# A change to a kernel

A Trainium2 kernel in Tile. Each change is traced through the code before it is run; then its result is given, and at the end why.

## The inputs

From the reference program:

~~~python
D_MODEL = 2048
BATCH = 1
SEQ = 256
DEPTH = 1
N_META = 16
CHUNK = 64
MIX_WIDTH = D_MODEL
GLA_WIDTH = MIX_WIDTH // 2
POOL_WIDTH = MIX_WIDTH - GLA_WIDTH
GLA_HEADS = 4
GLA_DV = GLA_WIDTH // GLA_HEADS
GLA_DK = GLA_DV // 2
GLA_KW = GLA_HEADS * GLA_DK
GATE_RANK = 16
GATE_TAU = 16.0
POOL_WINDOWS = (2, 4, 8, 16)
POOL_GROUPS = len(POOL_WINDOWS)
POOL_GC = POOL_WIDTH // POOL_GROUPS
D_FF = 4 * D_MODEL
EPS = 1e-6
SPLIT_POINTS = (
    GLA_KW,
    2 * GLA_KW,
    2 * GLA_KW + GLA_WIDTH,
    2 * GLA_KW + 2 * GLA_WIDTH,
    2 * GLA_KW + 2 * GLA_WIDTH + GATE_RANK,
)
D_IN = 2 * GLA_KW + 2 * GLA_WIDTH + GATE_RANK + POOL_WIDTH
kernel_name = "hybrid_gla_multiscale_pool_meta"
_drawn_inputs = setup_inputs
def setup_inputs(seed: int = 0) -> dict:
    key = jax.random.key(seed)
    ks = jax.random.split(key, 16)
    f32 = jnp.float32
    nrm = lambda k, shape, s: jax.random.normal(k, shape, f32) * s
    return {
        "x": nrm(ks[0], (BATCH, SEQ, D_MODEL), 1.0),
        "meta_tokens": nrm(ks[1], (N_META, D_MODEL), 1.0),
        "norm1_w": 1.0 + nrm(ks[2], (DEPTH, D_MODEL), 0.02),
        "w_in": nrm(ks[3], (DEPTH, D_MODEL, D_IN), D_MODEL ** -0.5),
        "gate_w2": nrm(ks[4], (DEPTH, GATE_RANK, GLA_KW), GATE_RANK ** -0.5),
        "gate_b": nrm(ks[5], (DEPTH, GLA_KW), 0.1),
        "gla_norm_w": 1.0 + nrm(ks[6], (DEPTH, GLA_DV), 0.02),
        "pool_w": nrm(ks[7], (DEPTH, POOL_GROUPS, POOL_GC, POOL_GC), POOL_GC ** -0.5),
        "pool_scale": 1.0 + nrm(ks[8], (DEPTH, POOL_WIDTH), 0.1),
        "w_out": nrm(ks[9], (DEPTH, MIX_WIDTH, D_MODEL), MIX_WIDTH ** -0.5),
        "norm2_w": 1.0 + nrm(ks[10], (DEPTH, D_MODEL), 0.02),
        "mlp_w1": nrm(ks[11], (DEPTH, D_MODEL, D_FF), D_MODEL ** -0.5),
        "mlp_w2": nrm(ks[12], (DEPTH, D_FF, D_MODEL), D_FF ** -0.5),
        "final_norm_w": 1.0 + nrm(ks[13], (D_MODEL,), 0.02),
    }
def setup_inputs(seed=0):
    import zlib
    import numpy as np
    out = dict(_drawn_inputs(seed))
    spreads = {}
    factors = {'norm1_w': 3.012,
     'gate_b': 3.486,
     'gla_norm_w': 20.308,
     'norm2_w': 10.806,
     'final_norm_w': 21.343,
     'pool_scale': 3.202}
    for name, (base, spread) in spreads.items():
        noise = np.random.default_rng([zlib.crc32(name.encode()), seed]).standard_normal(out[name].shape)
        drawn = base * np.exp(spread * noise) if base else spread * noise
        out[name] = __import__('jax').numpy.asarray(drawn.astype(out[name].dtype))
    for name, factor in factors.items():
        out[name] = (out[name] * factor).astype(out[name].dtype)
    return out
~~~

## The kernel

This version passes the check below.

~~~python
from contextlib import ExitStack
import concourse.bass as bass
import concourse.tile as tile
from concourse import mybir
from concourse._compat import with_exitstack
F32 = mybir.dt.float32
F32R = mybir.dt.float32r
I32 = mybir.dt.int32
AF = mybir.ActivationFunctionType
ALU = mybir.AluOpType
PSUM = bass.MemoryType.PSUM
P = 128
D = 2048
KD = D // P
S = 256
NT = S // P
META = 16
L = META + S
H = 4
DK = 128
DV = 256
RANK = 16
FF = 4 * D
GROUPS = 8
EPS = 1e-6
MAGIC = 0x5F3759DF
C_TRI, C_AFH, C_AFT, C_AFM, C_ID, C_ONE, C_MASK = 0, 128, 192, 320, 336, 464, 592
N_TRI, N_CONST = 336, 720
@with_exitstack
def hybrid_gla_pool_kernel(
    ctx: ExitStack,
    tc: tile.TileContext,
    wts: bass.AP,
    xT: bass.AP,
    x: bass.AP,
    meta: bass.AP,
    w_glr: bass.AP,
    gate_w2: bass.AP,
    rows: bass.AP,
    cols: bass.AP,
    pool_w: bass.AP,
    const: bass.AP,
    out: bass.AP,
):
    nc = tc.nc
    act, dve, pe = nc.scalar, nc.vector, nc.tensor
    cp = ctx.enter_context(tc.tile_pool(name="cp", bufs=1))
    big = ctx.enter_context(tc.tile_pool(name="big", bufs=1))
    mp = ctx.enter_context(tc.tile_pool(name="mp", bufs=4))
    rawp = ctx.enter_context(tc.tile_pool(name="rawp", bufs=3))
    hip = ctx.enter_context(tc.tile_pool(name="hip", bufs=4))
    lop = ctx.enter_context(tc.tile_pool(name="lop", bufs=4))
    accp = ctx.enter_context(tc.tile_pool(name="accp", bufs=4, space=PSUM))
    gpp = ctx.enter_context(tc.tile_pool(name="gpp", bufs=4, space=PSUM))
    gt = ctx.enter_context(tc.tile_pool(name="gt", bufs=4))
    gstack = ctx.enter_context(ExitStack())
    gq = gstack.enter_context(tc.tile_pool(name="gq", bufs=1))
    def acc():
        return accp.tile([P, 512], F32, tag="acc", name="acc")
    def gp():
        return gpp.tile([P, 512], F32, tag="gp", name="gp")
    def split(raw, hi, lo):
        act.copy(out=hi, in_=raw)
        dve.tensor_tensor(out=lo, in0=raw, in1=hi.bitcast(F32), op=ALU.subtract)
    side = []
    def idle():
        pass
    def run_side(n=1):
        for _ in range(min(n, len(side))):
            side.pop(0)()
    def raw_chunk(ci, parts=1):
        raw = rawp.tile([P, 2048], F32, tag="raw", name="raw")
        n = 2048 // parts
        for i in range(parts):
            nc.sync.dma_start(out=raw[:, i * n : (i + 1) * n], in_=wts[ci, :, i * n : (i + 1) * n])
        return raw
    def halves(raw):
        res = []
        for hf in range(2):
            hi = hip.tile([P, 1024], F32R, tag="hi", name="hi")
            lo = lop.tile([P, 1024], F32R, tag="lo", name="lo")
            split(raw[:, hf * 1024 : (hf + 1) * 1024], hi, lo)
            res.append((hi, lo))
        return res
    cst = cp.tile([P, N_CONST], F32, name="cst")
    ident = cst[:, C_ID : C_ID + P]
    col = cp.tile([P, 24], F32, name="col")
    n2, psc = col[:, 0:16], col[:, 16:24]
    one = cp.tile([P, 1], F32, name="one")
    dve.memset(one, 1.0)
    warm = cp.tile([P, 512], mybir.dt.bfloat16, name="warm")
    dve.memset(warm, 1.0)
    ps = gp()
    for _ in range(9):
        pe.matmul(ps, warm[:, :P], warm, start=True, stop=True)
    warm = cp.tile([P, 1], F32, name="warm1")
    act.activation(warm, one, AF.Exp)
    u_hi = big.tile([P, KD, L], F32R, tag="u_hi", name="u_hi")
    u_lo = big.tile([P, KD, L], F32R, tag="u_lo", name="u_lo")
    def load_x(k0, n):
        st = mp.tile([P, 4, L + 1], F32, tag="m", name="xTs")
        nc.sync.dma_start(out=st[:, :n], in_=xT[:, k0 : k0 + n, :])
        return st
    def make_u(k, st):
        w = st[:, L : L + 1]
        act.activation(u_hi[:, k, :], st[:, :L], AF.Copy, scale=w)
        dve.scalar_tensor_tensor(
            out=u_lo[:, k, :], in0=st[:, :L], scalar=w,
            in1=u_hi[:, k, :].bitcast(F32), op0=ALU.mult, op1=ALU.subtract,
        )
    early = gq.tile([P, 768], F32, tag="gw0", name="early")
    glr_raw, gb = early[:, 512:], early[:, :512]
    g2 = gq.tile([48, 512], F32, tag="gw1", name="g2")
    gnw = gq.tile([P, DV], F32, name="gnw")
    def rsqrt(dst, ssq, n, parts, w):
        v = cp.tile([P, w], F32, tag="rs_v", name="rs_v", bufs=2)[:parts]
        a = cp.tile([P, w], F32, tag="rs_a", name="rs_a", bufs=2)[:parts]
        dve.tensor_scalar(out=v, in0=ssq, scalar1=1.0 / n, scalar2=EPS, op0=ALU.mult, op1=ALU.add)
        dve.tensor_scalar(
            out=dst.bitcast(I32), in0=v.bitcast(I32), scalar1=-0.5, scalar2=float(MAGIC),
            op0=ALU.mult, op1=ALU.add,
        )
        for _ in range(3):
            dve.tensor_tensor(out=a, in0=v, in1=dst, op=ALU.mult)
            dve.scalar_tensor_tensor(out=a, in0=a, scalar=-0.5, in1=dst, op0=ALU.mult, op1=ALU.mult)
            dve.scalar_tensor_tensor(out=dst, in0=a, scalar=1.5, in1=dst, op0=ALU.add, op1=ALU.mult)
    ssq1 = cp.tile([P, 3], F32, name="ssq1")
    dve.memset(ssq1, 1.0)
    rstd = cp.tile([P, 3], F32, name="rstd")
    rbc = cp.tile([P, L], F32, name="rbc")
    def rms1():
        for t in range(3):
            n = P if t < 2 else META
            xn = mp.tile([P, D], F32, tag="m", name="xn")
            nc.sync.dma_start(out=xn[:n], in_=x[:, t, :] if t < 2 else meta)
            act.activation(xn[:n], xn[:n], AF.Square, accum_out=ssq1[:n, t : t + 1])
    def rms1_end():
        rsqrt(rstd, ssq1, D, P, 3)
    def rms1_rows():
        ps = gp()
        for t in range(3):
            n = P if t < 2 else META
            o = META + t * P if t < 2 else 0
            dg = gt.tile([P, P], F32, tag="sm", name="dg")
            dve.tensor_scalar(
                out=dg[:n, :n], in0=ident[:n, :n], scalar1=rstd[:n, t : t + 1], scalar2=None, op0=ALU.mult
            )
            pe.matmul(ps[:, o : o + n], cst[:n, C_ONE : C_ONE + P], dg[:n, :n], start=True, stop=True)
        dve.tensor_copy(out=rbc, in_=ps[:, :L])
    def ws_strip(raws, lo_t, side=None):
        n = L - lo_t
        ps = [acc(), acc()]
        for c, raw in enumerate(raws):
            if callable(raw):
                raw = raw()
            for hf, (hi, lo) in enumerate(halves(raw)):
                for j in range(4):
                    k = c * 8 + hf * 4 + j
                    for m in range(2):
                        o = ps[m][:, :n]
                        cs = slice(j * 256 + m * P, j * 256 + (m + 1) * P)
                        pe.matmul(o, hi[:, cs], u_hi[:, k, lo_t:L], start=k == 0, stop=False)
                        pe.matmul(o, hi[:, cs], u_lo[:, k, lo_t:L], start=False, stop=False)
                        pe.matmul(o, lo[:, cs], u_hi[:, k, lo_t:L], start=False, stop=k == KD - 1)
                run_side()
        return [p[:, :n] for p in ps]
    def as_chunk(ps, ci, a_hi, a_lo, off, ks, k0, first, last):
        hs = halves(raw_chunk(ci))
        for j in range(4):
            hi, lo = hs[j // 2]
            cs = slice((j % 2) * 512, (j % 2 + 1) * 512)
            k = k0 + j
            for t in range(NT):
                ts = slice(off + t * P, off + (t + 1) * P)
                st, sp = first and j == 0, last and j == 3
                pe.matmul(ps[t], a_hi[:, k, ts], hi[:, cs], start=st, stop=False)
                pe.matmul(ps[t], a_hi[:, k, ts], lo[:, cs], start=False, stop=False)
                pe.matmul(ps[t], a_lo[:, k, ts], hi[:, cs], start=False, stop=sp)
            if j % 2:
                run_side()
    kp = [acc() for _ in range(H)]
    for c in range(4):
        raw = rawp.tile([P, 2048], F32, tag="raw", name="raw")
        xs = {}
        if c == 0:
            steps = ((0, 1), (1, 1), (2, 2))
        else:
            steps = ((0, 4),)
        for o, n in steps:
            st = load_x(4 * c + o, n)
            for j in range(n):
                xs[o + j] = st[:, j]
            nc.sync.dma_start(
                out=raw[:, o * 512 : (o + n) * 512], in_=wts[c, :, o * 512 : (o + n) * 512]
            )
        w = []
        for hf in range(2):
            hi = hip.tile([P, 1024], F32R, tag="hi", name="hi")
            lo = lop.tile([P, 1024], F32R, tag="lo", name="lo")
            for j in (2 * hf, 2 * hf + 1):
                make_u(4 * c + j, xs[j])
                cs = slice((j % 2) * 512, (j % 2 + 1) * 512)
                split(raw[:, j * 512 : (j + 1) * 512], hi[:, cs], lo[:, cs])
            w.append((hi, lo))
        for jj in ((0,), (1,), (2, 3)) if c == 0 else ((0, 1), (2, 3)) if c < 3 else ((0, 1, 2, 3),):
            for m in range(H):
                for j in jj:
                    k = 4 * c + j
                    hi, lo = w[j // 2]
                    o = kp[m][:, :L]
                    cs = slice((j % 2) * 512 + m * P, (j % 2) * 512 + (m + 1) * P)
                    pe.matmul(o, hi[:, cs], u_hi[:, k, :], start=k == 0, stop=False)
                    pe.matmul(o, hi[:, cs], u_lo[:, k, :], start=False, stop=False)
                    pe.matmul(o, lo[:, cs], u_hi[:, k, :], start=False, stop=k == KD - 1)
    ci = 4
    nc.sync.dma_start(out=glr_raw, in_=w_glr)
    nc.sync.dma_start(out=cst, in_=const)
    nc.sync.dma_start(out=col, in_=cols)
    nc.sync.dma_start(out=g2, in_=gate_w2)
    nc.sync.dma_start(out=gb, in_=rows[:, 0:512].partition_broadcast(P))
    nc.sync.dma_start(out=gnw, in_=rows[:, 512:768].partition_broadcast(P))
    kT = [gq.tile([P, L], F32, name=f"kT{h}") for h in range(H)]
    for m in range(H):
        if m % 2:
            dve.tensor_copy(out=kT[m], in_=kp[m][:, :L])
        else:
            act.copy(out=kT[m], in_=kp[m][:, :L])
    def norm_k():
        for m in range(H):
            dve.tensor_tensor(out=kT[m], in0=kT[m], in1=rbc, op=ALU.mult)
    def norm_k_late():
        rms1_rows()
        norm_k()
    cr = gq.tile([P, N_TRI], F32R, name="cr")
    act.copy(out=cr, in_=cst[:, :N_TRI])
    side += [rms1, idle, idle, rms1_end, idle, norm_k_late]
    def ws_next(lo_t=0):
        nonlocal ci
        a, b = ci, ci + 1
        ci += 2
        return ws_strip([lambda: raw_chunk(a), lambda: raw_chunk(b)], lo_t)
    gl = gq.tile([P, KD, 48], F32R, tag="vn2", name="gl")
    glr_v = glr_raw.rearrange("p (k c) -> p k c", c=RANK)
    dve.memset(gl.bitcast(F32), 0.0)
    act.copy(out=gl[:, :, 0:16], in_=glr_v)
    dve.tensor_tensor(
        out=gl[:, :, 32:48], in0=glr_v, in1=gl[:, :, 0:16].bitcast(F32), op=ALU.subtract
    )
    ps = acc()
    for k in range(KD):
        pe.matmul(ps[:48, :L], gl[:, k, :], u_hi[:, k, :], start=k == 0, stop=False)
        pe.matmul(ps[:48, :L], gl[:, k, :], u_lo[:, k, :], start=False, stop=k == KD - 1)
    glrT = gq.tile([48, L], F32, name="glrT")
    act.copy(out=glrT, in_=ps[:48, :L])
    lgs = []
    def log_gates():
        lg, l_hi, l_lo = (mp.tile([P, 3, 512], d, tag="m", name="lg") for d in (F32, F32R, F32R))
        lgs.extend((l_hi, l_lo))
        g = mp.tile([P, 3, 512], F32, tag="m", name="g")
        dve.memset(g[:, 2], 0.0)
        for t in (2, 0, 1):
            n = P if t < 2 else META
            o = META + t * P if t < 2 else 0
            ps = gp()
            pe.matmul(ps[:n], glrT[:, o : o + n], g2, start=True, stop=True)
            dve.scalar_tensor_tensor(
                out=g[:n, t], in0=ps[:n], scalar=rstd[:n, t : t + 1], in1=gb[:n], op0=ALU.mult, op1=ALU.add
            )
        act.activation(lg, g, AF.Abs)
        act.activation(lg, lg, AF.Exp, scale=-1.0)
        act.activation(lg, lg, AF.Ln, bias=1.0)
        dve.scalar_tensor_tensor(out=lg, in0=g, scalar=0.0, in1=lg, op0=ALU.min, op1=ALU.subtract)
        split(lg, l_hi, l_lo)
    eG = [gq.tile([P, S], F32, name=f"eG{h}") for h in range(H)]
    ki = [gq.tile([P, S], F32, name=f"ki{h}") for h in range(H)]
    ke = [gq.tile([P, L], F32, name=f"ke{h}") for h in range(H)]
    ken = [gq.tile([P, 2 * DK], F32, name=f"ken{h}") for h in range(H)]
    dtot = gq.tile([P, H], F32, name="dtot")
    def gates(h, t):
        hs = slice(h * DK, (h + 1) * DK)
        ps = gp()
        if t < 2:
            n = 320 if t == 0 else 192
            r = cr[:, C_TRI : C_TRI + n]
            for i in range(2):
                pe.matmul(ps[:, :n], lgs[i][:, t, hs], r, start=i == 0, stop=i == 1)
            ts = slice(t * P, (t + 1) * P)
            act.activation(eG[h][:, ts], ps[:, 0:128], AF.Exp)
            act.activation(ki[h][:, ts], ps[:, 0:128], AF.Exp, scale=-1.0)
            act.activation(ke[h][:, 144 + 64 * t : 208 + 64 * t], ps[:, 128:192], AF.Exp)
            if t == 0:
                act.activation(ke[h][:, 16:144], ps[:, 192:320], AF.Exp)
        else:
            r = cr[:META, C_AFM : C_AFM + META]
            for i in range(2):
                pe.matmul(ps[:, :META], lgs[i][:META, 2, hs], r, start=i == 0, stop=i == 1)
            act.activation(ke[h][:, :META], ps[:, :META], AF.Exp)
            dve.tensor_tensor(out=ki[h], in0=kT[h][:, META:], in1=ki[h], op=ALU.mult)
            dve.tensor_tensor(out=ke[h][:, :144], in0=kT[h][:, :144], in1=ke[h][:, :144], op=ALU.mult)
            kv = ke[h][:, 144:].rearrange("p (t c) -> p t c", t=2)
            dve.tensor_tensor(
                out=kv, in0=kT[h][:, META:].rearrange("p (t c) -> p t c", t=2)[:, :, :64], in1=kv, op=ALU.mult
            )
            dve.tensor_tensor(
                out=dtot[:, h : h + 1], in0=eG[h][:, 63:64], in1=eG[h][:, 127:128], op=ALU.mult
            )
    def k_natural(h):
        ps = gp()
        pe.transpose(ps[:, :P], ke[h][:, META : META + P], ident)
        pe.transpose(ps[:META, P : 2 * P], ke[h][:, :META], ident)
        act.copy(out=ken[h][:, :P], in_=ps[:, :P])
        act.copy(out=ken[h][:META, P : 2 * P], in_=ps[:META, P : 2 * P])
    side += [log_gates, idle, idle]
    for h in range(H):
        for t in range(3):
            side.append(lambda h=h, t=t: gates(h, t))
    for h in range(H):
        side.append(lambda h=h: k_natural(h))
    vn = [gq.tile([P if t < 2 else META, H * DV], F32, tag=f"vn{t}", name=f"vn{t}") for t in range(3)]
    def values(i, p):
        vT = gt.tile([P, 544], F32, tag="tmp", name="vT")
        for m in range(2):
            dve.tensor_copy(out=vT[:, m * L : (m + 1) * L], in_=p[m])
        def back():
            for t in range(3):
                n = P if t < 2 else META
                o = META + t * P if t < 2 else 0
                ps = gp()
                for m in range(2):
                    pe.transpose(ps[:n, m * P : (m + 1) * P], vT[:, m * L + o : m * L + o + n], ident)
                act.activation(
                    vn[t][:, i * 256 : (i + 1) * 256], ps[:n, :256], AF.Copy, scale=rstd[:n, t : t + 1]
                )
        side.insert(0, back)
    for i in range(4):
        values(i, ws_next())
    qd = [gq.tile([P, S], F32, name=f"qd{h}") for h in range(H)]
    qi = [gq.tile([P, S], F32, name=f"qi{h}") for h in range(H)]
    st = mp.tile([P, H, 2, DV], F32, tag="m", name="st")
    sc = [gq.tile([P, S], F32, name=f"sc{h}") for h in range(H)]
    gw = [gq.tile([P, H * DV], F32, tag=f"gw{t}", name=f"gw{t}") for t in range(2)]
    ssqo = cp.tile([P, 2 * H], F32, name="ssqo")
    rso = cp.tile([P, 2 * H], F32, name="rso")
    def evac_q(h, p):
        dve.tensor_tensor(out=qd[h], in0=p, in1=rbc[:, META:], op=ALU.mult)
        dve.scalar_tensor_tensor(
            out=qd[h], in0=qd[h], scalar=float(DK) ** -0.5, in1=eG[h], op0=ALU.mult, op1=ALU.mult
        )
        qv, iv = (q[h].rearrange("p (t c) -> p t c", t=2) for q in (qd, qi))
        act.copy(out=iv[:, :, :64], in_=qv[:, :, :64])
        for t in range(2):
            dve.tensor_scalar(
                out=iv[:, t, 64:], in0=qv[:, t, 64:], scalar1=eG[h][:, t * P + 63 : t * P + 64],
                scalar2=None, op0=ALU.mult,
            )
    def states(h):
        vs = slice(h * DV, (h + 1) * DV)
        ps = gp()
        pe.matmul(ps[:, :DV], ken[h][:META, P : 2 * P], vn[2][:, vs], start=True, stop=True)
        act.copy(out=st[:, h, 0], in_=ps[:, :DV])
        ps = gp()
        pe.matmul(ps[:, :DV], ken[h][:, :P], vn[0][:, vs], start=True, stop=True)
        dve.scalar_tensor_tensor(
            out=st[:, h, 1], in0=st[:, h, 0], scalar=dtot[:, h : h + 1],
            in1=ps[:, :DV], op0=ALU.mult, op1=ALU.add,
        )
    def scores(h):
        ps = gp()
        dve.memset(sc[h], 0.0)
        for t in range(2):
            ts = slice(t * P, (t + 1) * P)
            pe.matmul(ps[:, ts], ki[h][:, ts], qd[h][:, ts], start=True, stop=True)
            pe.matmul(
                ps[:64, 256 + 64 * t : 320 + 64 * t], ke[h][:, 144 + 64 * t : 208 + 64 * t],
                qd[h][:, t * P + 64 : (t + 1) * P], start=True, stop=True,
            )
        for t in range(2):
            ts = slice(t * P, (t + 1) * P)
            dve.copy_predicated(
                out=sc[h][:, ts], mask=cst[:, C_MASK : C_MASK + P].bitcast(I32), data=ps[:, ts]
            )
        act.copy(
            out=sc[h][:64].rearrange("p (t c) -> p t c", t=2)[:, :, 64:],
            in_=ps[:64, 256:384].rearrange("p (t c) -> p t c", t=2),
        )
    def output(h, t):
        vs = slice(h * DV, (h + 1) * DV)
        ts = slice(t * P, (t + 1) * P)
        ps = gp()
        pe.matmul(ps[:, :DV], qi[h][:, ts], st[:, h, t], start=True, stop=False)
        pe.matmul(ps[:, :DV], sc[h][:, ts], vn[t][:, vs], start=False, stop=True)
        i = t * H + h
        junk = gt.tile([P, 544], F32, tag="tmp", name="junk")[:, :DV]
        act.activation(junk, ps[:, :DV], AF.Square, accum_out=ssqo[:, i : i + 1])
        dve.tensor_tensor(out=gw[t][:, vs], in0=ps[:, :DV], in1=gw[t][:, vs], op=ALU.mult)
    def evac_r(s, ps):
        for t in range(2):
            g = gw[t][:, s * 512 : (s + 1) * 512]
            act.activation(g, ps[t], AF.Silu, scale=rstd[:, t : t + 1])
            for h in range(2):
                dve.tensor_tensor(
                    out=g[:, h * DV : (h + 1) * DV], in0=g[:, h * DV : (h + 1) * DV], in1=gnw, op=ALU.mult
                )
    for i in range(2):
        p = ws_next(META)
        for m in range(2):
            evac_q(2 * i + m, p[m])
            side.append(lambda h=2 * i + m: states(h))
            side.append(lambda h=2 * i + m: scores(h))
    def evac_hl(hi, lo, ps):
        act.copy(out=hi, in_=ps)
        dve.tensor_tensor(out=lo, in0=ps, in1=hi.bitcast(F32), op=ALU.subtract)
    for s in range(2):
        rp = [acc(), acc()]
        for c in range(4):
            as_chunk(rp, ci, u_hi, u_lo, META, 4, 4 * c, c == 0, c == 3)
            ci += 1
        evac_r(s, rp)
        for h in (2 * s, 2 * s + 1):
            for t in range(2):
                side.append(lambda h=h, t=t: output(h, t))
    mg = []
    def gla_norm(t):
        rsqrt(rso[:, t * H : (t + 1) * H], ssqo[:, t * H : (t + 1) * H], DV, P, H)
        for h in range(H):
            vs = slice(h * DV, (h + 1) * DV)
            dve.tensor_scalar(
                out=gw[t][:, vs], in0=gw[t][:, vs], scalar1=rso[:, t * H + h : t * H + h + 1],
                scalar2=None, op0=ALU.mult,
            )
    def gla_T(t, b):
        if not mg:
            mg.append(mp.tile([P, 8, S], F32R, tag="m", name="mg_hi"))
            mg.append(mp.tile([P, 8, S], F32R, tag="m", name="mg_lo"))
        ps = gp()
        for j in range(4):
            k = b * 4 + j
            pe.transpose(ps[:, j * P : (j + 1) * P], gw[t][:, k * P : (k + 1) * P], ident)
        pv = ps.rearrange("p (j c) -> p j c", c=P)
        ts = slice(t * P, (t + 1) * P)
        evac_hl(mg[0][:, 4 * b : 4 * b + 4, ts], mg[1][:, 4 * b : 4 * b + 4, ts], pv)
    for t in range(2):
        side.append(lambda t=t: gla_norm(t))
        for b in range(2):
            side.append(lambda t=t, b=b: gla_T(t, b))
    mo = []
    def pooling(g, p):
        pu = gt.tile([P, 2, L], F32, tag="tmp", name="pu")
        for m in range(2):
            dve.tensor_tensor(out=pu[:, m], in0=p[m], in1=rbc, op=ALU.mult)
        pw = gt.tile([P, 2, 256], F32, tag="pw", name="pw", bufs=2)
        nc.sync.dma_start(out=pw, in_=pool_w[:, g])
        def rest():
            cur, lo = pu, 0
            for i in range(g + 1):
                w = 1 << i
                nxt = gt.tile([P, 2, L], F32, tag="tmp", name="win")
                lo += w
                dve.tensor_tensor(
                    out=nxt[:, :, lo:], in0=cur[:, :, lo:], in1=cur[:, :, lo - w : L - w], op=ALU.add
                )
                cur = nxt
            y = gt.tile([P, 2, L], F32, tag="tmp", name="y")[:, :, META:]
            dve.scalar_tensor_tensor(
                out=y, in0=cur[:, :, META:], scalar=1.0 / (2 << g), in1=pu[:, :, META:],
                op0=ALU.mult, op1=ALU.subtract,
            )
            wh = gt.tile([P, 4, 256], F32R, tag="wh", name="wh", bufs=1)
            wl = gt.tile([P, 4, 256], F32R, tag="wl", name="wl", bufs=1)
            split(pw, wh[:, :2], wl[:, :2])
            split(y, wh[:, 2:], wl[:, 2:])
            if not mo:
                mo.append(mp.tile([P, 8, S], F32R, tag="m", name="mo_hi"))
                mo.append(mp.tile([P, 8, S], F32R, tag="m", name="mo_lo"))
            for m in range(2):
                ps = gp()
                for k in range(2):
                    ms = slice(m * P, (m + 1) * P)
                    pe.matmul(ps[:, :S], wh[:, k, ms], wh[:, 2 + k], start=k == 0, stop=False)
                    pe.matmul(ps[:, :S], wh[:, k, ms], wl[:, 2 + k], start=False, stop=False)
                    pe.matmul(ps[:, :S], wl[:, k, ms], wh[:, 2 + k], start=False, stop=k == 1)
                c = 2 * g + m
                act.activation(mo[0][:, c], ps[:, :S], AF.Copy, scale=psc[:, c : c + 1])
                dve.scalar_tensor_tensor(
                    out=mo[1][:, c], in0=ps[:, :S], scalar=psc[:, c : c + 1],
                    in1=mo[0][:, c].bitcast(F32), op0=ALU.mult, op1=ALU.subtract,
                )
        return rest
    for g in range(4):
        p = ws_next()
        if g == 3:
            while side:
                side.pop(0)()
        side.append(pooling(g, p))
    gstack.close()
    lp = ctx.enter_context(tc.tile_pool(name="lp", bufs=1))
    zt = ctx.enter_context(tc.tile_pool(name="zt", bufs=3))
    h = lp.tile([P, NT, D], F32, name="h")
    for t in range(NT):
        nc.sync.dma_start(out=h[:, t, :], in_=x[:, t, :])
    fw = lp.tile([P, D], F32, name="fw")
    nc.gpsimd.dma_start(out=fw, in_=rows[:, 768 : 768 + D].partition_broadcast(P))
    dve.tensor_scalar(out=fw, in0=fw, scalar1=-1.0 / 8192.0, scalar2=None, op0=ALU.mult)
    ssq2 = cp.tile([P, NT, 4], F32, name="ssq2")
    rs2 = cp.tile([P, NT], F32, name="rs2")
    tot = cp.tile([P, NT], F32, name="tot")
    ssq3 = cp.tile([P, NT, 5], F32, name="ssq3")
    rs3 = cp.tile([P, NT], F32, name="rs3")
    u2_hi = big.tile([P, KD, S], F32R, tag="u_hi", name="u2_hi")
    u2_lo = big.tile([P, KD, S], F32R, tag="u_lo", name="u2_lo")
    def add_h(p, t, a, b, ssq=None):
        hs = h[:, t, a:b]
        dve.tensor_tensor(out=hs, in0=p, in1=hs, op=ALU.add)
        if ssq is not None:
            junk = zt.tile([P, 512], F32, tag="r", name="junk2")[:, : b - a]
            act.activation(junk, hs, AF.Square, accum_out=ssq)
    def turn4(src):
        ps = gp()
        for j in range(4):
            pe.transpose(ps[:, j * P : (j + 1) * P], src[:, j * P : (j + 1) * P], ident)
        return ps
    def make_u2(s, t):
        ps = turn4(h[:, t, s * 512 : (s + 1) * 512])
        ts = slice(t * P, (t + 1) * P)
        for j in range(4):
            k = 4 * s + j
            pj = ps[:, j * P : (j + 1) * P]
            act.activation(u2_hi[:, k, ts], pj, AF.Copy, scale=n2[:, k : k + 1])
            dve.scalar_tensor_tensor(
                out=u2_lo[:, k, ts], in0=pj, scalar=n2[:, k : k + 1],
                in1=u2_hi[:, k, ts].bitcast(F32), op0=ALU.mult, op1=ALU.subtract,
            )
    wo = {}
    for src, s in (("g", 0), ("g", 1), ("o", 0), ("o", 1), ("g", 2), ("o", 2), ("g", 3), ("o", 3)):
        if src == "g":
            wo[s] = [acc(), acc()]
        a = mg if src == "g" else mo
        for c in range(2):
            as_chunk(wo[s], ci, a[0], a[1], 0, 4, 4 * c, src == "g" and c == 0, src == "o" and c == 1)
            ci += 1
        if src == "o":
            for t in range(NT):
                add_h(wo[s][t], t, s * 512, (s + 1) * 512, ssq2[:, t, s : s + 1])
            for t in range(NT):
                side.append(lambda s=s, t=t: make_u2(s, t))
    for t in range(NT):
        dve.tensor_reduce(out=tot[:, t : t + 1], in_=ssq2[:, t, :], axis=mybir.AxisListType.X, op=ALU.add)
    rsqrt(rs2, tot, D, P, NT)
    dve.tensor_tensor(out=rs2, in0=rs2, in1=rs2, op=ALU.mult)
    rz = {}
    def mlp1(g):
        nonlocal ci
        z_hi = mp.tile([P, 8, S], F32R, tag="m", name="z_hi")
        z_lo = mp.tile([P, 8, S], F32R, tag="m", name="z_lo")
        rz[g] = (z_hi, z_lo)
        for s in range(2):
            ps = [acc(), acc()]
            for c in range(4):
                as_chunk(ps, ci, u2_hi, u2_lo, 0, 4, 4 * c, c == 0, c == 3)
                ci += 1
            for t in range(NT):
                r = zt.tile([P, 512], F32, tag="r", name="r")
                act.activation(r, ps[t], AF.Relu, scale=rs2[:, t : t + 1])
                q = zt.tile([P, 512], F32, tag="q", name="q")
                dve.scalar_tensor_tensor(
                    out=q, in0=ps[t], scalar=0.0, in1=r, op0=ALU.max, op1=ALU.mult
                )
                def back(s=s, t=t, q=q):
                    pv = turn4(q).rearrange("p (j c) -> p j c", c=P)
                    ts = slice(t * P, (t + 1) * P)
                    evac_hl(z_hi[:, 4 * s : 4 * s + 4, ts], z_lo[:, 4 * s : 4 * s + 4, ts], pv)
                side.append(back)
    def mlp2(g):
        nonlocal ci
        z_hi, z_lo = rz.pop(g)
        for s in range(4):
            ps = [acc(), acc()]
            for c in range(2):
                as_chunk(ps, ci, z_hi, z_lo, 0, 4, 4 * c, c == 0, c == 1)
                ci += 1
            for t in range(NT):
                add_h(ps[t], t, s * 512, (s + 1) * 512)
    mlp1(0)
    for g in range(1, GROUPS):
        mlp1(g)
        mlp2(g - 1)
    z_hi, z_lo = rz.pop(GROUPS - 1)
    e_hi = big.tile([P, KD, S], F32R, tag="u_hi", name="e_hi").rearrange("p k c -> p (k c)")
    e_lo = big.tile([P, KD, S], F32R, tag="u_lo", name="e_lo").rearrange("p k c -> p (k c)")
    def finish(t, n):
        dve.tensor_reduce(out=tot[:, t : t + 1], in_=ssq3[:, t, :n], axis=mybir.AxisListType.X, op=ALU.add)
        v, a, y = (cp.tile([P, 1], F32, name=f"fin{i}{t}") for i in range(3))
        dve.tensor_scalar(out=v, in0=tot[:, t : t + 1], scalar1=1.0 / D, scalar2=EPS, op0=ALU.mult, op1=ALU.add)
        dve.tensor_scalar(
            out=y.bitcast(I32), in0=v.bitcast(I32), scalar1=-0.5, scalar2=float(MAGIC), op0=ALU.mult, op1=ALU.add
        )
        f = 3.0
        for i in range(3):
            dve.scalar_tensor_tensor(out=a, in0=y, scalar=v, in1=y, op0=ALU.mult, op1=ALU.mult)
            o = y if i < 2 else rs3[:, t : t + 1]
            dve.scalar_tensor_tensor(out=o, in0=a, scalar=-f, in1=y, op0=ALU.add, op1=ALU.mult)
            f = 12.0 if i == 0 else 768.0
        for s in range(4):
            hs = h[:, t, s * 512 : (s + 1) * 512]
            if s % 2:
                act.activation(hs, hs, AF.Copy, scale=rs3[:, t : t + 1])
            else:
                dve.tensor_scalar(out=hs, in0=hs, scalar1=rs3[:, t : t + 1], scalar2=None, op0=ALU.mult)
            nc.sync.dma_start(out=out[t * P : (t + 1) * P, s * 512 : (s + 1) * 512], in_=hs)
    tail = []
    for s in range(4):
        ws = []
        for c in range(2):
            raw = raw_chunk(ci)
            ci += 1
            if s == 2:
                for hf in range(2):
                    o = c * 2048 + hf * 1024
                    hi, lo = e_hi[:, o : o + 1024], e_lo[:, o : o + 1024]
                    split(raw[:, hf * 1024 : (hf + 1) * 1024], hi, lo)
                    ws.append((hi, lo))
            else:
                ws += halves(raw)
        tail.append(ws)
        todo = ((0, (s,)), (1, (s,))) if s < 2 else () if s == 2 else ((0, (2, 3)), (1, (2, 3)))
        for t, strips in todo:
            for q in strips:
                parts = 2 if (t, q) == (1, 3) else 1
                w = 512 // parts
                for i in range(parts):
                    ps = acc()
                    for k in range(8):
                        hi, lo = tail[q][k // 2]
                        cs = slice((k % 2) * 512 + i * w, (k % 2) * 512 + (i + 1) * w)
                        ts = slice(t * P, (t + 1) * P)
                        pe.matmul(ps[:, :w], z_hi[:, k, ts], hi[:, cs], start=k == 0, stop=False)
                        pe.matmul(ps[:, :w], z_hi[:, k, ts], lo[:, cs], start=False, stop=False)
                        pe.matmul(ps[:, :w], z_lo[:, k, ts], hi[:, cs], start=False, stop=k == 7)
                    a = q * 512 + i * w
                    add_h(ps[:, :w], t, a, a + w, ssq3[:, t, q + i : q + i + 1])
                    dve.tensor_tensor(
                        out=h[:, t, a : a + w], in0=h[:, t, a : a + w], in1=fw[:, a : a + w], op=ALU.mult
                    )
            if s == 3:
                finish(t, 4 + t)
def _weights(np, w_in, w_out, w1, w2):
    def ws(a):
        n = a.shape[1] // 256
        b = a.reshape(2, 8, P, n, 256).transpose(3, 0, 2, 1, 4)
        return b.reshape(n * 2, P, 2048)
    def st(a):
        c, n = a.shape[0] // 512, a.shape[1] // 512
        b = a.reshape(c, 4, P, n, 512).transpose(3, 0, 2, 1, 4)
        return b.reshape(n, c, P, 2048)
    parts = [st(w_in[:, 512:1024]).reshape(-1, P, 2048), ws(w_in[:, 1024:2048]), ws(w_in[:, 0:512])]
    parts.append(st(w_in[:, 2048:3072]).reshape(-1, P, 2048))
    parts.append(ws(w_in[:, 3088:4112]))
    o = st(w_out)
    for s, half in ((0, 0), (1, 0), (0, 1), (1, 1), (2, 0), (2, 1), (3, 0), (3, 1)):
        parts.append(o[s, 2 * half : 2 * half + 2])
    a, b = st(w1), st(w2)
    def m1(g):
        parts.append(a[2 * g : 2 * g + 2].reshape(-1, P, 2048))
    def m2(g):
        parts.append(b[:, 2 * g : 2 * g + 2].reshape(-1, P, 2048))
    m1(0)
    for g in range(1, GROUPS):
        m1(g)
        m2(g - 1)
    m2(GROUPS - 1)
    return np.concatenate(parts, axis=0)
def _constants(np):
    c = np.zeros((P, N_CONST), np.float32)
    i = np.arange(P)
    same = (i[:, None] // 64) == (i[None, :] // 64)
    upto = same & (i[:, None] <= i[None, :])
    c[:, C_ID : C_ID + P] = np.eye(P)
    c[:, C_TRI : C_TRI + P] = upto / 16.0
    c[:, C_AFH : C_AFH + 64] = (same & (i[:, None] > i[None, :]))[:, :64] / 16.0
    c[:, C_AFT : C_AFT + P] = (i[:, None] > i[None, :]) / 16.0
    c[:, C_ONE : C_ONE + P] = 1.0
    c[:, C_MASK : C_MASK + P] = upto
    j = np.arange(META)
    c[:META, C_AFM : C_AFM + META] = (j[:, None] > j[None, :]) / 16.0
    return c
def kernel(**inputs):
    import numpy as np
    import concourse.bacc as bacc
    from concourse.bass_utils import run_bass_kernel_spmd
    f = {n: np.asarray(a) for n, a in inputs.items()}
    x, meta = f["x"][0], f["meta_tokens"]
    w_in = f["w_in"][0]
    seq = np.concatenate([meta, x], axis=0)
    g2 = np.zeros((48, 512), np.float32)
    g2[0:16] = f["gate_w2"][0]
    g2[32:48] = f["gate_w2"][0]
    arrays = {
        "wts": _weights(np, w_in, f["w_out"][0], f["mlp_w1"][0], f["mlp_w2"][0]),
        "xT": np.concatenate([seq, f["norm1_w"]], axis=0).T.reshape(KD, P, L + 1).transpose(1, 0, 2),
        "x": x.reshape(NT, P, D).transpose(1, 0, 2),
        "meta": meta,
        "w_glr": w_in[:, 3072:3088].reshape(KD, P, RANK).transpose(1, 0, 2).reshape(P, KD * RANK),
        "gate_w2": g2,
        "rows": np.concatenate([f["gate_b"][0], f["gla_norm_w"][0], f["final_norm_w"]])[None, :],
        "cols": np.concatenate(
            [f["norm2_w"][0].reshape(KD, P).T,
             f["pool_scale"][0].reshape(8, P).T], axis=1),
        "pool_w": f["pool_w"][0].reshape(4, 2, P, 256).transpose(2, 0, 1, 3),
        "const": _constants(np),
    }
    arrays = {f"in_{n}": np.ascontiguousarray(a) for n, a in arrays.items()}
    nc = bacc.Bacc("TRN2", target_bir_lowering=False, num_devices=1)
    args = [
        nc.dram_tensor(n, a.shape, mybir.dt.from_np(a.dtype), kind="ExternalInput").ap()
        for n, a in arrays.items()
    ]
    args.append(nc.dram_tensor("out_0", (S, D), F32, kind="ExternalOutput").ap())
    with tile.TileContext(nc) as tc:
        hybrid_gla_pool_kernel(tc, *args)
    r = run_bass_kernel_spmd(nc, [arrays], core_ids=[0])
    return np.asarray(r.results[0]["out_0"]).reshape(1, S, D)
~~~

## The check

Each version is built for the chip and then run in the instruction-level simulator with its race detector on. The run must end, and the outputs must be finite and agree with the reference within bounds. A version can fail by a data race, a semaphore race, a deadlock, NaN or inf, wrong values, a read of memory that it has not written, or a refusal by the build. The simulator fills memory that was never written with NaN and refuses most reads of bytes that still belong to an earlier tile. Tile gives a tile its slot at its first write; tiles of one tag take their slots in the order in which the code first writes them, while other ready work may be reordered; a deadlock over slots is found when the kernel is built.

## Change 1, to the kernel above

~~~diff
--- before.py
+++ after.py
@@ -128,12 +128,13 @@
     dve.memset(ssq1, 1.0)
     rstd = cp.tile([P, 3], F32, name="rstd")
     rbc = cp.tile([P, L], F32, name="rbc")
-    def rms1():
-        for t in range(3):
-            n = P if t < 2 else META
-            xn = mp.tile([P, D], F32, tag="m", name="xn")
-            nc.sync.dma_start(out=xn[:n], in_=x[:, t, :] if t < 2 else meta)
-            act.activation(xn[:n], xn[:n], AF.Square, accum_out=ssq1[:n, t : t + 1])
+    xn = {}
+    def rms1_load(t):
+        xn[t] = mp.tile([P, D], F32, tag="m", name="xn")
+        nc.sync.dma_start(out=xn[t] if t < 2 else xn[t][:META], in_=x[:, t, :] if t < 2 else meta)
+    def rms1_sum(t):
+        v = xn[t] if t < 2 else xn[t][:META]
+        act.activation(v, v, AF.Square, accum_out=ssq1[: P if t < 2 else META, t : t + 1])
     def rms1_end():
         rsqrt(rstd, ssq1, D, P, 3)
     def rms1_rows():
@@ -233,7 +234,13 @@
         norm_k()
     cr = gq.tile([P, N_TRI], F32R, name="cr")
     act.copy(out=cr, in_=cst[:, :N_TRI])
-    side += [rms1, idle, idle, rms1_end, idle, norm_k_late]
+    for t in range(3):
+        side.append(lambda t=t: rms1_sum(t))
+    side += [idle, rms1_end, idle, norm_k_late]
+    def first_loads():
+        for t in range(3):
+            rms1_load(t)
+    side.insert(0, first_loads)
     def ws_next(lo_t=0):
         nonlocal ci
         a, b = ci, ci + 1
@@ -312,8 +319,8 @@
         act.copy(out=ken[h][:META, P : 2 * P], in_=ps[:META, P : 2 * P])
     side += [log_gates, idle, idle]
     for h in range(H):
-        for t in range(3):
-            side.append(lambda h=h, t=t: gates(h, t))
+        for t in range(2):
+            side.append(lambda h=h, t=t: [gates(h, i) for i in ((0,), (1, 2))[t]])
     for h in range(H):
         side.append(lambda h=h: k_natural(h))
     vn = [gq.tile([P if t < 2 else META, H * DV], F32, tag=f"vn{t}", name=f"vn{t}") for t in range(3)]
@@ -331,7 +338,7 @@
                 act.activation(
                     vn[t][:, i * 256 : (i + 1) * 256], ps[:n, :256], AF.Copy, scale=rstd[:n, t : t + 1]
                 )
-        side.insert(0, back)
+        side.insert(side.index(norm_k_late) + 1 if norm_k_late in side else 0, back)
     for i in range(4):
         values(i, ws_next())
     qd = [gq.tile([P, S], F32, name=f"qd{h}") for h in range(H)]
@@ -491,7 +498,7 @@
         if g == 3:
             while side:
                 side.pop(0)()
-        side.append(pooling(g, p))
+        side.insert(1, pooling(g, p))
     gstack.close()
     lp = ctx.enter_context(tc.tile_pool(name="lp", bufs=1))
     zt = ctx.enter_context(tc.tile_pool(name="zt", bufs=3))
@@ -499,8 +506,10 @@
     for t in range(NT):
         nc.sync.dma_start(out=h[:, t, :], in_=x[:, t, :])
     fw = lp.tile([P, D], F32, name="fw")
-    nc.gpsimd.dma_start(out=fw, in_=rows[:, 768 : 768 + D].partition_broadcast(P))
-    dve.tensor_scalar(out=fw, in0=fw, scalar1=-1.0 / 8192.0, scalar2=None, op0=ALU.mult)
+    def load_fw():
+        nc.sync.dma_start(out=fw, in_=rows[:, 768 : 768 + D].partition_broadcast(P))
+    def scale_fw():
+        dve.tensor_scalar(out=fw, in0=fw, scalar1=-1.0 / 8192.0, scalar2=None, op0=ALU.mult)
     ssq2 = cp.tile([P, NT, 4], F32, name="ssq2")
     rs2 = cp.tile([P, NT], F32, name="rs2")
     tot = cp.tile([P, NT], F32, name="tot")
@@ -581,6 +590,7 @@
             for t in range(NT):
                 add_h(ps[t], t, s * 512, (s + 1) * 512)
     mlp1(0)
+    side += [load_fw, idle, idle, idle, scale_fw]
     for g in range(1, GROUPS):
         mlp1(g)
         mlp2(g - 1)
~~~

### Trace

1. The hunks in order.
   - `rms1` splits into `rms1_load(t)` and `rms1_sum(t)`, sharing dict `xn` (pool `mp`, tag "m", 4 slots; columns of `ssq1`).
   - The side list becomes `first_loads`, three sums, `idle`, `rms1_end`, `idle`, `norm_k_late`.
   - Twelve gate entries become eight, where the second of each head does t=1 and t=2.
   - `back` goes behind `norm_k_late` while that is queued, else to index 0.
   - `pooling`'s `rest` goes in at index 1 instead of the end.
   - `fw` is loaded on the sync queue by `load_fw` and scaled by `scale_fw`, both queued after `mlp1(0)`.

2. The split load. `nc.sync.dma_start(out=xn[t] if t < 2 else xn[t][:META], ...)` fills 128 x 2048 for t=0,1 and 16 rows for t=2. `rms1_sum` squares exactly those rows in place, so the unfilled rows of `xn[2]` are never read. `ssq1[: P if t < 2 else META, ...]` parses as a slice ending at 128 or 16. The rest of column 2 holds 1.0 from `dve.memset(ssq1, 1.0)`. Are slots available? Three xn tiles follow the six `xTs` tiles, each of which is released by `make_u`, emitted earlier. No later instruction is needed to free them, so no cycle forms.

3. Pops per strip. `ws_strip` calls `run_side()` once per half: 4 per `ws_next`. `as_chunk` calls it for odd j: 2 per chunk. The initial list has 8 entries, then `log_gates, idle, idle`, 8 gates and 4 `k_natural`: 23 in all.

4. Value strips, by hand.
   - Strip 0 pops `first_loads`, sum 0, sum 1, sum 2. `values(0)` finds `norm_k_late` at index 3 and puts back0 at 4, before `log_gates`.
   - Strip 1 pops `idle, rms1_end, idle, norm_k_late`. `values(1)` puts back1 at 0: [back1, back0, log_gates, ...].
   - Strip 2 pops back1, back0, `log_gates`, `idle`. back2 goes to the front.
   - Strip 3 pops back2, `idle`, gates(0,0), gates(0,1)+(0,2). back3 goes to the front.
   
   Does a `back` read `rstd` before it exists? `rms1_end` is emitted in strip 1 and the first `back` in strip 2, so no. `log_gates` reads `rstd` and `glrT` in strip 2, both written. `norm_k_late` rewrites `kT` in strip 1 and gates(h,2) first multiplies by it in strip 3.

5. Tag "tmp" has four slots. vT0 and vT1 wait together; both are released in strip 2 before vT2 is written. Swapping back1 and back0 changes nothing, because they write different columns, `i * 256 : (i + 1) * 256`. `vn[2]` shares tag "vn2" with `gl`, whose last readers are the 48-row matmuls emitted before any `back`.

6. Tag "m" in `log_gates`: `g`, `lg`, `l_hi`, `l_lo` need all four slots. The three xn tiles end with the sums of strip 0, emitted earlier, so the slots come free without help from later code. `l_hi` and `l_lo` then live until gates(3,2).

7. Query strips. The first pops back3, gates(1,0), gates(1,1)+(1,2), gates(2,0). `evac_q(0)` and `evac_q(1)` then read all of `eG[0]` and `eG[1]`. Is the second half of `eG[1]` there? It is written by gates(1,1), the third pop. The second strip pops gates(2,1)+(2,2), gates(3,0), gates(3,1)+(3,2), `k_natural(0)`; `evac_q(2)` and `evac_q(3)` find `eG[2]` and `eG[3]` complete. Within a merged entry t=1 precedes t=2, so `ki` and `ke` hold their exponentials before the multiply, and `dtot` reads `eG` columns 63 and 127 from t=0. Each `gates` takes its own `gp()` bank; two in a row fit in four.

8. Gate strips. Eleven entries remain: `k_natural` 1 to 3 and four states/scores pairs. The first strip's 8 pops end with states(2). `evac_r(0)` then writes `gw`, whose slots held `early` and `g2`, last read in `log_gates`. Four outputs are appended. The second strip pops scores(2), states(3), scores(3) and those four outputs, with one pop on an empty list, which `min(n, len(side))` permits. Each `output(h, t)` follows its scores, states and `evac_r`. After `evac_r(1)`, outputs of heads 2 and 3 and the six norm/transpose entries are queued.

9. Pooling with `side.insert(1, pooling(g, p))`.
   - g=0: four outputs popped; list [norm0, rest0, T00, T01, norm1, T10, T11].
   - g=1: norm0, rest0, T00, T01 popped; list [norm1, rest1, T10, T11].
   - g=2: all four popped; inserting at 1 into an empty list gives [rest2].
   - g=3: rest2 popped, the drain finds nothing, and rest3 is left.
   
   Does `gla_norm` always precede its `gla_T`? Yes, each norm stays at index 0 and leaves first. rest3 runs after `gstack.close()`, but it touches `gt`, `mp`, `gp` and `psc` only, no `gq` tile.

10. The new order makes `mo` before `mg`. Is there a shortage in tag "m"? `st` ended with output(3,1), popped in strip g=0; `l_hi` and `l_lo` ended earlier. Two `mo` and two `mg` tiles take four free slots. z tiles come after the last reads of `mg` and `mo`, already emitted when the first `back` of `mlp1(0)` writes. rest3 runs at the first pop of ("g",0), well ahead of ("o",0), so columns 6 and 7 of `mo` are written before being read. `mg` is complete after strip g=2.

11. "tmp" and "pw" in pooling. Each rest runs before the next `pu` is written. Inside rest3 the chain holds `pu`, the current window and the next one, with older windows released by the following add: at most four. "pw" with two slots never has more than one pending.

12. `fw`. After `mlp1(0)` the list is [back, back, load_fw, idle, idle, idle, scale_fw]. `mlp1(1)`'s first strip has 8 pops and consumes all seven. Could the two backs be late for `mlp2(0)`? They go first, as `+=` appends behind them. `fw` is thus loaded and scaled long before the tail's `in1=fw[:, a : a + w]`. The DMA is float32 to float32 without a cast or accumulate, which the Trainium skill's DMA page allows from SP; a repeated source is allowed there too. The load gives 128 rows of 8 KiB, far below the 65,535 descriptor limit. `scale_fw` runs on the vector engine in place over what the DMA wrote, a tracked dependency on one tile, and it happens once, so the factor stays -1/8192.

13. Later items. The deferred first write of `fw` takes its slot in `lp` on ground freed by `gstack.close()`, whose tiles have all their accessors emitted. `make_u2` entries for s=3 still go out in the first chunk of `mlp1(0)`, while k=12..15 is read in the fourth. No pool, tile size or count has grown, so space is unchanged.

14. Weighing. Every moved reader was found after its writer, and no tag needs a slot that only later code frees. The arithmetic is the same. The riskiest new access is `evac_q(1)` reading `eG[1]`, closed by the merged gate entry that runs third in that strip; next is `mo` taking slots before `mg`, closed by output(3,1) ending `st`. A pass is expected.

Verdict before the run: it passes the check (chance of passing: 93 in 100).

### Result

The version passed the check.

## Why change 1 passed

A near version deadlocked:

~~~text
DeadlockException: Deadlock detected!
Tile wh_2410 (needed by I-2412, InstTensorCopy from kernel.py::63) is waiting for a slot of tag 'wh' (without tag= or offset=, a tile's tag is its name) of pool 'gt' (bufs=1); all of that tag's slots are held by wh_2344.
Tile pw_2493 (needed by I-2494, InstDMACopy from kernel.py::461) is waiting for a slot of tag 'pw' (without tag= or offset=, a tile's tag is its name) of pool 'gt' (bufs=2); all of that tag's slots are held by pw_2108, pw_2271.
Tile y_2342 (needed by I-2343, InstTensorScalarPtr from kernel.py::473) is waiting for a slot of tag 'tmp' of pool 'gt' (bufs=4); all of that tag's slots are held by pu_1947, pu_2105, pu_2268, win_2340.
[cut]
~~~

From that version to this one:

~~~diff
--- before.py
+++ after.py
@@ -321,7 +321,5 @@
     for h in range(H):
         for t in range(2):
-            side.append(lambda h=h, t=t: gates(h, t))
-    for h in range(H):
-        side.append(lambda h=h: gates(h, 2))
+            side.append(lambda h=h, t=t: [gates(h, i) for i in ((0,), (1, 2))[t]])
     for h in range(H):
         side.append(lambda h=h: k_natural(h))
@@ -501,5 +499,5 @@
             while side:
                 side.pop(0)()
-        side.append(pooling(g, p))
+        side.insert(1, pooling(g, p))
     gstack.close()
     lp = ctx.enter_context(tc.tile_pool(name="lp", bufs=1))
~~~

The place that decides it is tag "tmp" of pool `gt`, four slots. Each `pooling` call writes `pu` at once, but only its deferred `rest` releases it, and `rest` needs its own window and `y` tiles. `side.insert(1, pooling(g, p))` puts each `rest` second in the queue, or first when the queue is empty. With four pops per `ws_strip`, rest0, rest1 and rest2 each come out in the next strip, before the next `pu` is written. One `pu` is then live, plus two windows, or one window and `y`: three slots.

The near version appended `rest`, and its separate `gates(h, 2)` entries made the queue four longer. By the code, 13 entries stand before the pooling strips. Three strips pop 12, so `pu` of g=0, 1 and 2 are all written before any `rest` runs. rest0 takes the fourth slot for its window and finds none for `y`.

The message shows this: y_2342 waits while `tmp` is held by "pu_1947, pu_2105, pu_2268, win_2340". Those slots free only through instructions at or after the one writing `y`. The `wh` and `pw` waits follow: wh_2344 still needs `split(y, ...)`, and two `pw` tiles wait for later rests.

The rule, from the message and code: a tile needs a free slot at its first write, and tiles whose readers depend on that write, or on work that waits behind it, hold theirs.

On a chip. No chip run of this version is shown, and a pass in the simulator leaves that open.

The trace in hindsight. The forecast was right. Step 11 decided it: "Each rest runs before the next `pu` is written", resting on the queue lists of step 9, which recount correctly. Its bound of four is loose, as three slots suffice. Step 14 ranked `evac_q(1)` and `mo` before `mg` as the riskiest places, whereas the near run failed on "tmp". The pass settles in the simulator the doubts on `eG[1]`, the "m" slots and the moved `fw` load. No step rested on left-out lines.

To carry over. When deferred work is requeued, or entries ahead of it are split or merged, count pops per strip and list which tiles of each tag are live when each deferred piece runs, including those it must still allocate itself.
